# A change to a kernel

A Trainium2 kernel in raw Bass. Each change is traced through the code before it is run; then its result is given, and at the end why.

## The inputs

From the reference program:

~~~python
D_MODEL = 1024
BATCH = 1
SEQ = 1024
DEPTH = 2
CHUNK = 64
N_EVEN = (DEPTH + 1) // 2
N_ODD = DEPTH // 2
RMS_EPS = 1e-6
L2_EPS = 1e-6
F32 = jnp.float32
BRANCH_WIDTH = D_MODEL // 2
MIX_WIDTH = 2 * BRANCH_WIDTH
GDN_HEAD_DIM = 128
GDN_HEADS = BRANCH_WIDTH // GDN_HEAD_DIM
GDN_CONV = 4
SWA_HEAD_DIM = 64
SWA_Q_HEADS = BRANCH_WIDTH // SWA_HEAD_DIM
SWA_KV_HEADS = SWA_Q_HEADS // 4
SWA_KV_WIDTH = SWA_KV_HEADS * SWA_HEAD_DIM
SWA_WINDOW = 128
SWA_WINDOW_CHUNKS = SWA_WINDOW // CHUNK
REL_BUCKETS = 32
REL_MAX_DIST = SWA_WINDOW
S5_GROUP = 16
S5_GROUPS = BRANCH_WIDTH // S5_GROUP
S5_STATE = 64
RWKV_HEAD_DIM = 64
RWKV_HEADS = BRANCH_WIDTH // RWKV_HEAD_DIM
RWKV_DECAY_LORA = 64
RWKV_A_LORA = 64
RWKV_GN_EPS = 64e-5
RWKV_SHIFT_WIDTH = 3 * BRANCH_WIDTH + RWKV_DECAY_LORA + RWKV_A_LORA
EVEN_SIZES = (3 * BRANCH_WIDTH, GDN_HEADS, GDN_HEADS, BRANCH_WIDTH, BRANCH_WIDTH, SWA_KV_WIDTH, SWA_KV_WIDTH, BRANCH_WIDTH)
EVEN_COLS = sum(EVEN_SIZES)
~~~

The reference program's inputs, by name, type and shape:

~~~text
x: float32 [1, 1024, 1024]
even_norm: float32 [1, 1024]
even_w_in: float32 [1, 1024, 3336]
gdn_conv_w: float32 [1, 4, 1536]
gdn_a_log: float32 [1, 4]
gdn_dt_bias: float32 [1, 4]
gdn_out_norm: float32 [1, 128]
swa_q_norm: float32 [1, 64]
swa_k_norm: float32 [1, 64]
swa_sinks: float32 [1, 8]
even_w_out: float32 [1, 1024, 1024]
rel_bias: float32 [32, 8]
odd_norm: float32 [1, 1024]
odd_w_in: float32 [1, 1024, 3200]
s5_lambda_re: float32 [1, 32, 64]
s5_lambda_im: float32 [1, 32, 64]
s5_log_step: float32 [1, 32]
s5_b_re: float32 [1, 32, 64, 16]
s5_b_im: float32 [1, 32, 64, 16]
s5_c_re: float32 [1, 32, 16, 64]
s5_c_im: float32 [1, 32, 16, 64]
s5_d: float32 [1, 512]
s5_w_glu: float32 [1, 512, 1024]
rwkv_mu: float32 [1, 1664]
rwkv_w0: float32 [1, 512]
rwkv_w2: float32 [1, 64, 512]
rwkv_a0: float32 [1, 512]
rwkv_a2: float32 [1, 64, 512]
rwkv_k_k: float32 [1, 512]
rwkv_k_a: float32 [1, 512]
rwkv_r_k: float32 [1, 8, 64]
rwkv_ln_w: float32 [1, 512]
rwkv_ln_b: float32 [1, 512]
odd_w_out: float32 [1, 1024, 1024]
~~~

## The kernel

This version passes the check below. Parts that the changes do not touch are left out, as marked.

~~~python
from contextlib import ExitStack
import math
import numpy as np
import concourse.bass as bass
from concourse import mybir
F32 = mybir.dt.float32
F32R = mybir.dt.float32r
I32 = mybir.dt.int32
ALU = mybir.AluOpType
ACT = mybir.ActivationFunctionType
AX = mybir.AxisListType.X
D, T, P = 1024, 1024, 128
KT = D // P
NT = T // P
W = D // 2
WB = W // P
# ... lines 17 to 57 left out
    for at, n, scale, eps in ((0, 8, 1, 64 * RMS_EPS), (8, 2, 1 / 64, RMS_EPS), (10, 4, 128, 128 * L2_EPS), (14, 4, 1, L2_EPS)):
# ... lines 59 to 68 left out
class Core:
    def __init__(self, nc, ctx):
        self.nc, self.ctx = nc, ctx
        self.taken = []
        self.output_stored = [nc.alloc_semaphore(name=f"output_stored{i}") for i in range(3)]
        ctx.enter_context(nc.allow_non_contiguous_dma(reason="per-channel vectors"))
        self.base = -(-nc.sbuf_base // 64) * 64
# ... lines 76 to 101 left out
    def at(self, col, shape, rows=(0, P)):
        n = int(np.prod(shape))
        (lo, area), = [(lo, area) for lo, hi, area in self.areas if lo <= col and col + n <= hi]
        v = area[rows[0]:rows[1], col - lo:col - lo + n]
        if len(shape) == 1:
            return v
        names = "abcd"[:len(shape)]
        return v.rearrange(f"p ({' '.join(names)}) -> p {' '.join(names)}", **{x: s for x, s in zip(names[1:], shape[1:])})
# ... lines 110 to 113 left out
A_BIG = 4224
A_F = [20608 + 4096 * i for i in range(7)]
# ... lines 116 to 133 left out
def norm_transpose(co, tag, src, gain, ahead, first=None, kept=None, stored=()):
# ... lines 135 to 147 left out
    gained, summed, squared, rooted, inverted, scaled, turned, gained_x, high, low_even, low_odd, one_hot = (
# ... lines 149 to 252 left out
def project_ahead(co, tag, w, blocks, small=None):
    co.weights_in = [co.sem(f"{tag}_w{i}") for i in range(3)]
    co.small_in = co.sem(f"{tag}_small_in")
    loads = [(weight_slot(co, n), w[:, blocks[n][0]:blocks[n][0] + P].rearrange("(k p) n -> p k n", p=P), co.weights_in[n]) for n in range(3)]
# ... lines 257 to 278 left out
def side_by_side(co, *programs):
    of = lambda name: [program[name] for program in programs if name in program]
    with co.nc.Block() as block:
        @block.sync
        def _(sp):
            in_turn(sp, *of("sync"))
        @block.tensor
        def _(pe):
            in_turn(pe, *of("tensor"))
        @block.gpsimd
        def _(pool):
            in_turn(pool, *of("gpsimd"))
        @block.scalar
        def _(act):
            in_turn(act, *of("scalar"))
        @block.vector
        def _(dve):
            in_turn(dve, *of("vector"))
    for program in programs:
        co.release(program.get("old", ()))
# ... lines 299 to 305 left out
def project(co, tag, w, blocks, conv_w=None, small=None, mu=None, also=None, beside=None, glu=None):
# ... lines 307 to 322 left out
    cw_in, high, low, multiplied, evacuated, convolved, tanhed, finished, pads, dch = (
# ... lines 324 to 347 left out
    co.u_spilled, co.finished, co.small_out = spilled, finished, small_out
    co.convolved = convolved
    tmp_of = lambda n: tmp[0 if n in glu_no else post_no.get(n, 0) % 2]
    with nc.Block() as block:
# ... lines 352 to 373 left out
        def _(pe):
# ... lines 375 to 382 left out
            for n in range(NB):
# ... lines 384 to 388 left out
                pe.wait_ge(low, n + 1)
                if n >= 2 and n - 2 in evac_no:
                    pe.wait_ge(evacuated, evac_no[n - 2] + 1)
                if n in glu_no:
# ... lines 393 to 399 left out
                    if glu_no[n] == 0:
                        pe.wait_ge(glu["low"], WB)
# ... lines 402 to 422 left out
        def _(pool):
# ... lines 424 to 429 left out
            for n in range(NB):
                aside.upto(n - 0.5)
                pool.wait_ge(high, n + 1)
                nc.gpsimd.tensor_tensor(wl[n % 2], wr[n % NW], wh[n % 2].bitcast(F32), ALU.subtract).then_inc(low, 1)
# ... lines 434 to 436 left out
        def _(act):
            def high_part(n):
# ... lines 439 to 441 left out
                nc.scalar.activation(wh[n % 2], wr[n % NW], ACT.Copy).then_inc(high, 1)
# ... lines 443 to 464 left out
            for n, (col, kind, dst) in enumerate(blocks):
# ... lines 466 to 494 left out
                if n in post_no and n not in glu_no:
# ... lines 496 to 501 left out
                    nc.scalar.activation(t_, dst if kind == "conv" else out, ACT.Tanh).then_inc(tanhed, 1)
# ... lines 503 to 511 left out
        def _(dve):
# ... lines 513 to 522 left out
            for n, (col, kind, dst) in enumerate(blocks):
# ... lines 524 to 529 left out
                if kind == "shift":
                    link(nc.vector.tensor_tensor(dst, x[:, 3:3 + T], x[:, 4:4 + T], ALU.subtract))
                    nc.vector.scalar_tensor_tensor(dst, dst, mus[:, c:c + 1], x[:, 4:4 + T], ALU.mult, ALU.add).then_inc(convolved, 1)
                if kind == "conv":
# ... lines 534 to 536 left out
                    nc.vector.scalar_tensor_tensor(dst, x[:, 1:1 + T], cw[:, c, 0:1], dst, ALU.mult, ALU.add).then_inc(convolved, 1)
# ... lines 538 to 553 left out
def norm_blocks(co, tag, items, params, fetch=(), ahead=(), late=None, expand=None):
    nc = co.nc
    old = co.old_sems() if late is not None else []
    R, Q = 32, T // 4
    sq = [co.at(A_T + 1024 * i, (T,)) for i in range(3)]
    rows = co.at(A_T + 2048, (Q,))
    high, low = co.row_parts
# ... lines 561 to 566 left out
    paired, squared, summed, rooted, inverted, high_r, low_r, spread, normed, gated, fetched = (co.sem(f"{tag}_{x}") for x in (
# ... lines 568 to 570 left out
    gates = [n for n, item in enumerate(items) if item[3] is not None]
    with nc.Block() as block:
        if fetch or ahead:
            @block.sync
            def _(sp):
                for dst, src, sem in ahead:
                    sp.dma_start(dst, src).then_inc(sem, 16)
                if late is not None:
                    sp.dma_start(*late).then_inc(late_in, 16)
                for dst, src in fetch:
                    sp.dma_start(dst, src).then_inc(fetched, 16)
                if fetch:
                    sp.wait_ge(fetched, 16 * len(fetch))
        @block.scalar
        def _(act):
            for n, item in enumerate(items):
# ... lines 587 to 590 left out
                nc.scalar.activation(sq[n % 3], item[0], ACT.Square).then_inc(squared, 1)
# ... lines 592 to 594 left out
            for q, (_, of) in enumerate(quarters):
                nc.scalar.activation(high[:, of], rows, ACT.Copy, scale=own_quarter[:, q:q + 1]).then_inc(high_r, 1)
        @block.gpsimd
        def _(pool):
            for n in gates:
                pool.wait_ge(squared, n + 1)
# ... lines 601 to 603 left out
        def _(pe):
            for n, item in enumerate(items):
                pe.wait_ge(squared, n + 1)
# ... lines 607 to 623 left out
        def _(dve):
# ... lines 625 to 630 left out
            for q, (_, of) in enumerate(quarters):
                dve.wait_ge(high_r, q + 1)
                nc.vector.scalar_tensor_tensor(low[:, of], rows, own_quarter[:, q:q + 1], high[:, of].bitcast(F32), ALU.mult, ALU.subtract).then_inc(low_r, 1)
            for n, (x, group, gain, gate) in enumerate(items):
                dve.wait_ge(spread, n + 1)
                if gate is not None:
                    dve.wait_ge(gated, gates.index(n) + 1)
# ... lines 638 to 643 left out
    rows = slice(32 * b, 32 * b + 32)
    return nc.scalar.activation(dst[rows, first:first + 4, :], store[rows, first:first + 4, 32 * b:32 * b + 32], ACT.Copy)
def invert(co, tag, store, at, first_bank=0, four=False, pace=lambda t: t, paces={}, ready=None, free=None):
# ... lines 647 to 658 left out
    cleared, chain, x_ready, v_ready, zeroed, x_placed, v_placed, y_made, y_out, z_made, x10_out, z_out, yy_made, yy_out, zz_made, zz_out = (
        co.sem(f"{tag}_{x}") for x in ("cleared", "chain", "x_ready", "v_ready", "zeroed", "x_placed", "v_placed", "y_made", "y_out", "z_made",
                                       "x10_out", "z_out", "yy_made", "yy_out", "zz_made", "zz_out"))
    pace_of = lambda name: paces.get(name, pace)
    def gpsimd(pool):
# ... lines 664 to 667 left out
        nc.gpsimd.memset(v, 0.0).then_inc(cleared, 1)
        pool.wait_ge(cleared, 1)
        nc.gpsimd.memset(strided(v, 0, (B + 1, B)), 1.0).then_inc(cleared, 1)
# ... lines 671 to 673 left out
    def vector(dve):
# ... lines 675 to 678 left out
        if ready is not None:
            dve.wait_ge(*ready)
        link(nc.vector.transpose(strided(ub, 0, (1, B), (B, B)), strided(dc, 0, (1, B), (B, M))))
        dve.wait_ge(cleared, 2)
# ... lines 683 to 725 left out
    def scalar(act):
# ... lines 727 to 732 left out
        for h in range(2):
# ... lines 734 to 737 left out
            copy(ym[quarter[1], ms, :], bank(quarter[1], pair[h][0], 32), -1.0).then_inc(y_out, 1)
            copy(ym[quarter[3], ms, :], bank(quarter[3], pair[h][1], 32), -1.0).then_inc(y_out, 1)
# ... lines 740 to 747 left out
    def tensor(pe):
# ... lines 749 to 765 left out
        for h in range(2):
            yield step(35 + 2 * h)
            pe.wait_ge(x_ready, 1)
            if h and not four:
                pe.wait_ge(y_out, 2)
# ... lines 771 to 775 left out
        for h in range(2):
            yield step(40 + 3 * h)
            pe.wait_ge(v_ready, 1)
            pe.wait_ge(y_out, 4)
# ... lines 780 to 810 left out
    return dict(gpsimd=gpsimd, vector=vector, scalar=scalar, tensor=tensor, finished=finished, made=((zz_made, 4), (zz_out, 4)))
# ... lines 812 to 831 left out
def gdn_front(co, a_log, dt_bias):
# ... lines 833 to 848 left out
    rows = co.at(A_F[3] + 3072, (Q,))
    high, low = (co.rounded(f"k_rows_{n}", A_F[3] + 1024 * i, (T,)) for i, n in enumerate(("hi", "lo")))
# ... lines 851 to 859 left out
    loaded, on_act, on_dve, on_pe, squared, summed, rooted, inverted, high_r, low_r, spread, normed, cumulated, products, decayed, n_made, clipped, sliced, rowed, headed, dch = (
        co.sem(f"gdf_{x}") for x in ("loaded", "on_act", "on_dve", "on_pe", "squared", "summed", "rooted", "inverted", "high_r", "low_r", "spread", "normed",
                                     "cumulated", "products", "decayed", "n_made", "clipped", "sliced", "rowed", "headed", "dch"))
    co.n_sliced, co.n_made = sliced, n_made
# ... lines 864 to 867 left out
    def scalar(act):
        def square(n):
# ... lines 870 to 872 left out
            nc.scalar.activation(sq[n % 3], k[:, n, :], ACT.Square).then_inc(squared, 1)
# ... lines 874 to 899 left out
        for q, (_, of) in enumerate(quarters):
            nc.scalar.activation(high[:, of], rows, ACT.Copy, scale=own_quarter[:, q:q + 1]).then_inc(high_r, 1)
# ... lines 902 to 920 left out
    def tensor(pe):
        for n in range(HG):
            yield n + 2
            pe.wait_ge(squared, n + 1)
# ... lines 925 to 964 left out
    def vector(dve):
# ... lines 966 to 991 left out
        for q, (_, of) in enumerate(quarters):
            dve.wait_ge(high_r, q + 1)
            nc.vector.scalar_tensor_tensor(low[:, of], rows, own_quarter[:, q:q + 1], high[:, of].bitcast(F32), ALU.mult, ALU.subtract).then_inc(low_r, 1)
# ... lines 995 to 1010 left out
    return dict(sync=sync, scalar=scalar, tensor=tensor, vector=vector)
# ... lines 1012 to 1020 left out
    VN, R, S = co.at(G + 5120, (HG, P)), co.at(A_BIG + 15552, (HG, P)), co.at(A_T + 3072, (HG, P))
# ... lines 1022 to 1154 left out
    return dict(gpsimd=gpsimd, tensor=tensor, vector=vector, scalar=scalar)
def bias_beside(co, rel_bias, early):
# ... lines 1157 to 1160 left out
    co.skew = nc.dram_tensor("bias_by_query", (heads, 64 * 192), F32, kind="Internal").ap()
    tabled, hotted, tabulated, skewed = (co.sem(f"bias_{x}") for x in ("tabled", "hotted", "tabulated", "skewed"))
    def sync(sp):
        yield 3
        sp.dma_start(rb, rel_bias).then_inc(tabled, 16)
        loads = early(sp)
        due = next(loads)
        while due <= 6:
            yield due
            due = next(loads)
# ... lines 1171 to 1177 left out
        yield from loads
# ... lines 1179 to 1186 left out
    return dict(sync=sync, tensor=tensor, vector=vector)
# ... lines 1188 to 1193 left out
def swa_attend(co, sinks, zb, ahead):
# ... lines 1195 to 1207 left out
    scored, added, maxed, inverted, powered, normed, turned, pt_out, mixed, gated, dch = (
        co.sem(f"swa_{x}") for x in ("scored", "added", "maxed", "inverted", "powered", "normed", "turned", "pt_out", "mixed", "gated", "dch"))
# ... lines 1210 to 1212 left out
    def sync(sp):
# ... lines 1214 to 1222 left out
        for to, src, sem in ahead:
# ... lines 1224 to 1232 left out
    def tensor(pe):
# ... lines 1234 to 1238 left out
        for n in range(-1, steps + 1):
            if n >= 1:
# ... lines 1241 to 1251 left out
                last.then_inc(mixed, 1)
# ... lines 1253 to 1279 left out
    def vector(dve):
# ... lines 1281 to 1291 left out
        for n in range(-1, steps + 1):
            if n >= 1:
                yield 10 * n + 1
                dve.wait_ge(mixed, n)
# ... lines 1296 to 1320 left out
    def scalar(act):
# ... lines 1322 to 1327 left out
        for n in range(-1, steps):
# ... lines 1329 to 1332 left out
                nc.scalar.activation(es[i], es[i], ACT.Exp).then_inc(powered, 1)
                for m in range(C * WB):
                    nc.scalar.activation(sc[i][:, m, :], sc[i][:, m, :], ACT.Exp, bias=nm[i][:, m:m + 1], accum_out=sm[i][:, m:m + 1]).then_inc(powered, 1)
            if n >= 0:
                yield 10 * n + 7
                if n >= 2:
                    act.wait_ge(mixed, n - 1)
                for c in range(C):
                    act.wait_ge(turned, C * n + c + 1)
# ... lines 1342 to 1348 stand in the diff
    here = A_F[4]
    sq = [co.at(here + 1024 * i, (T,)) for i in range(N)]
    high, low = (co.rounded(f"eo_rows_{n}", here + 2048 + 1024 * i, (T,)) for i, n in enumerate(("hi", "lo")))
    rows = co.at(here, (Q,))
    scale, eps = (co.at(A_CST + C_PARAM + 2 + i, (1,)) for i in range(2))
    own_quarter = co.at(A_CST + C_QUARTER, (4,))
    quarters = [(slice(32 * q, 32 * q + 32), slice(Q * q, Q * q + Q)) for q in range(4)]
    squared, summed, rooted, inverted, high_r, low_r, spread, gated = (
        co.sem(f"eo_{n}") for n in ("squared", "summed", "rooted", "inverted", "high_r", "low_r", "spread", "gated"))
    normed = co.sem("eo_normed")
    def scalar(act):
        yield 1
        for n in range(N):
            nc.scalar.activation(sq[n], x[n], ACT.Square).then_inc(squared, 1)
# ... lines 1363 to 1367 left out
        for q, (_, of) in enumerate(quarters):
            nc.scalar.activation(high[:, of], rows, ACT.Copy, scale=own_quarter[:, q:q + 1]).then_inc(high_r, 1)
    def tensor(pe):
        yield 4
        for n in range(N):
            pe.wait_ge(squared, n + 1)
# ... lines 1374 to 1376 left out
        for n in range(N):
            yield 10.95 + 0.1 * n
            pe.wait_ge(low_r, 4)
            for h in range(2):
# ... lines 1381 to 1384 left out
                nc.tensor.matmul(co.ps[:, 6 + h, :], spreader, low[:, hs], start=True, stop=False)
                nc.tensor.matmul(co.ps[:, 6 + h, :], spreader, high[:, hs], start=False, stop=True).then_inc(spread, 1)
    def vector(dve):
        yield 3
        for n in range(2):
            dve.wait_ge(squared, n + 1)
# ... lines 1391 to 1396 left out
        for q, (_, of) in enumerate(quarters):
            dve.wait_ge(high_r, q + 1)
            nc.vector.scalar_tensor_tensor(low[:, of], rows, own_quarter[:, q:q + 1], high[:, of].bitcast(F32), ALU.mult, ALU.subtract).then_inc(low_r, 1)
        for n in range(2, N):
            dve.wait_ge(squared, n + 1)
            nc.vector.tensor_tensor(x[n], x[n], gate[n], ALU.mult).then_inc(gated, 1)
        yield 12
        for n in range(N):
            dve.wait_ge(gated, n + 1)
            for h in range(2):
                hs = slice(512 * h, 512 * h + 512)
# ... lines 1408 to 1414 stand in the diff
        mh[:len(split[0])], ml[:len(split[1])] = split
    split = len(split[0]) if split else 0
    wh, wl = co.xt
    wr = [co.at(w_at + 1024 * i, (D,)) for i in range(3)]
    rr = [co.at(A_T + 1024 * i, (D,)) for i in range(3)]
    w_rows = [slice(row, row + P) for row in rows]
    loaded = fetched or [co.sem(f"{tag}_w{i}") for i in range(3)]
    resin = [co.sem(f"{tag}_r{i}") for i in range(3)]
# ... lines 1423 to 1435 stand in the diff
        for k in range(KT):
# ... lines 1437 to 1442 stand in the diff
            sp.dma_start(wr[k % 3], w[w_rows[k], :]).then_inc(loaded[k % 3], 16)
            if k < 6 + split:
                sp.dma_start(rr[k - 3 - split], res[(k - 3 - split) * P:(k - 2 - split) * P, :]).then_inc(resin[k - 3 - split], 16)
        for t in range(NT):
            sp.wait_ge(added, t + 1)
            sp.dma_start(dst[t * P:(t + 1) * P, :], to[t]).then_inc(stored[t % 3], 16)
            if t + 3 < NT:
                if not keep:
                    sp.wait_ge(stored[t % 3], 16 * (t // 3 + 1))
                sp.dma_start(rr[t % 3], res[(t + 3) * P:(t + 4) * P, :]).then_inc(resin[t % 3], 16)
        if not keep:
            for i in range(3):
# ... lines 1455 to 1461 stand in the diff
                act.wait_ge(*ready[k])
            nc.scalar.activation(mh[k], mixed[k], ACT.Copy).then_inc(high_m, 1)
            act.wait_ge(loaded[k % 3], 16 * (k // 3 + 1))
            nc.scalar.activation(wh[:, slots[k], :], wr[k % 3], ACT.Copy).then_inc(high_w, 1)
        if keep:
            yield base + 40
            for t in range(NT - 1):
                act.wait_ge(added, t + 1)
                if t:
                    act.wait_ge(summed, t)
                nc.scalar.activation(junk, keep[t], ACT.Square, accum_out=ss[:, t:t + 1]).then_inc(summed, 1)
                act.wait_ge(squared, t + 1)
                nc.scalar.activation(sd[:, t:t + 1], ss[:, t:t + 1], ACT.Sqrt).then_inc(rooted, 1)
    def tensor(pe):
        def products(t, k):
            ts_ = slice(t * P, (t + 1) * P)
            for h in range(2):
                hs = slice(h * 512, (h + 1) * 512)
                last = three_passes(nc, co.ps[:, 2 * (t % 4) + h, :], (mh[k][:, ts_], ml[k][:, ts_]), (wh[:, slots[k], hs], wl[:, slots[k], hs]), k == 0, k == KT - 1)
# ... lines 1481 to 1497 stand in the diff
            pe.wait_ge(added, t - 3)
            for k in range(KT):
# ... lines 1500 to 1506 stand in the diff
            nc.vector.tensor_tensor(wl[:, slots[k], :], wr[k % 3], wh[:, slots[k], :].bitcast(F32), ALU.subtract).then_inc(low_w, 1)
        yield base + 40
        for t in range(NT):
            dve.wait_ge(multiplied, t + 1)
            dve.wait_ge(resin[t % 3], 16 * (t // 3 + 1))
            nc.vector.tensor_tensor(to[t], rr[t % 3], co.ps[:, 2 * (t % 4):2 * (t % 4) + 2, :].rearrange("p b n -> p (b n)"), ALU.add).then_inc(added, 1)
            if keep and t < NT - 1:
                dve.wait_ge(summed, t + 1)
                nc.vector.tensor_scalar(ss[:, t:t + 1], ss[:, t:t + 1], 1.0 / D, RMS_EPS, ALU.mult, ALU.add).then_inc(squared, 1)
                dve.wait_ge(rooted, t + 1)
                nc.vector.reciprocal(rs[:, t:t + 1], sd[:, t:t + 1]).then_inc(rated, 1)
    return dict(sync=sync, scalar=scalar, tensor=tensor, vector=vector)
def start(co):
    nc = co.nc
    co.constants_in, co.identity_in, set_ = co.sem("constants"), co.sem("identity"), co.sem("epsilons")
    co.xt = [co.rounded(f"xt_{n}", A_BIG + 8192 * i, (KT, T)) for i, n in enumerate(("hi", "lo"))]
    co.w_parts = [[co.rounded(f"w_{n}{i}", A_F[5] + 3072 + 2048 * m + 1024 * i, (KT, P)) for i in range(2)] for m, n in enumerate(("hi", "lo"))]
    co.small_parts = co.rounded("wsmall_parts", A_EARLY, (KT, 16))
    co.chunk_r = co.rounded("one_chunk", A_MISC + 992, (NT,))
    co.gc_rows = co.rounded("gc_rows", A_MISC + 864, (P,))
    co.gc_by_head = co.rounded("gc_by_head", A_BIG + 7744, (HG, P))
    co.row_parts = [co.rounded(f"rows_{n}", A_T + 1024 * i, (T,)) for i, n in enumerate(("hi", "lo"))]
    co.row_parts_big = [co.rounded(f"rows_big_{n}", A_BIG + 1024 * i, (T,)) for i, n in enumerate(("hi", "lo"))]
    co.row_parts_out = [co.rounded(f"rows_out_{n}", A_F[6] + 1024 * i, (T,)) for i, n in enumerate(("hi", "lo"))]
    co.two_pairs_r = co.rounded("two_pairs", A_T + 3632, (2, P))
    co.hot_r = co.rounded("one_hot", A_MISC + 832, (32,))
    co.pairs_r = co.rounded("pairs", A_T + 3072, (5, P))
    co.eps_at = {RMS_EPS: A_MISC + 568, GN_EPS: A_MISC + 569, 128 * L2_EPS: A_MISC + 570, 64 * RMS_EPS: A_MISC + 571}
# ... lines 1535 to 1539 left out
def even_layer(co, a, cst, x, dst):
# ... lines 1541 to 1547 left out
    zg = nc.dram_tensor("even_gates", (2 * WB, P, T), F32, kind="Internal").ap()
    blocks += [(EVEN["za"] + P * b, "gate", zg[b]) for b in range(WB)]
    blocks += [(EVEN["zb"] + P * b, "gate", zg[WB + b]) for b in range(WB)]
    kvb = nc.dram_tensor("even_keys", (2, P, T), F32, kind="Internal").ap()
# ... lines 1552 to 1554 left out
    qn, kn, on = (co.at(A_MISC + 560 + i, (1,)) for i in range(3))
# ... lines 1556 to 1563 left out
    norm_blocks(co, "eq", [(x_, 64, qn, None) for x_ in qb] + [(kb, 64, kn, None)] + [(x_, 128, 1.0, None) for x_ in q], 0, late=(kb, kvb[0]), expand=(co.gc_by_head, co.gc_rows),
                fetch=[(vb, kvb[1])] + [(zb[b], zg[WB + b]) for b in range(WB)] + [(za[b], zg[b]) for b in range(WB)])
    w_in = [co.sem(f"eout_w{k}", kept=True) for k in range(3)]
    w_ahead = [(co.at(A_F[3] + 1024 * k, (D,)), a["even_w_out"][0][W + k * P:W + (k + 1) * P, :], sem) for k, sem in enumerate(w_in)]
    side_by_side(co, swa_attend(co, a["swa_sinks"][0], co.at(A_F[6], (WB, T)), w_ahead), gdn_state(co))
    kept = [co.at(A_F[4 if t < 4 else 3] + 1024 * (t % 4), (D,)) for t in range(NT)]
    out_stored = [co.sem(f"eout_stored{i}", kept=True) for i in range(3)]
    cleared = clearing(co, at=100)
    normed, delta_normed = delta_norm(co, v, on, za)
    side_by_side(co, cleared, normed,
                 project_out(co, "eout", a["even_w_out"][0], zb + v, [A_F[0] + 1024 * k for k in range(KT)], [A_F[6] + 1024 * k for k in range(WB)] + [A_F[2] + 1024 * k for k in range(WB)],
                             x, dst, out_stored, NORM_PACES, {WB + b: (delta_normed, 2 * b + 2) for b in range(WB)}, (delta_normed, 2 * WB), A_F[3],
                             rows=[(W + k * P) % D for k in range(KT)], early=WB, fetched=w_in, keep=kept))
    return dict(kept=kept, stored=[(out_stored[i], 16 * len(range(i, NT, 3))) for i in range(3)])
SG, SP, SCH, SC8 = 32, 64, 16, 8
# ... lines 1579 to 1603 left out
        self.before = [[whole[:, 0:2, :], whole[:, 2:4, :]], half]
# ... lines 1605 to 1623 left out
    co.s5_loaded, co.b_in, co.d_in = (co.sem(f"s5_{x}", kept=True) for x in ("loaded", "b_in", "d_in"))
# ... lines 1625 to 1638 left out
    co.c_in = co.sem("s5_c_in")
    return [(co.s5.cnat[i][:, :, d, :], a[f"s5_c_{name}"][0].rearrange("g c p -> (g c) p").rearrange("(n q) p -> q n p", q=P), co.c_in)
            for i, name in enumerate(("re", "im")) for d in range(2)]
def s5_beside(co, a, u5, y5, ahead):
# ... lines 1643 to 1648 left out
    co.r7_loads = 16 * len(ahead)
    (step_out, rates, grown, angles, turned_angles, c_turned, c_taken, bp_made, ck_made, bp_turned, bp_taken, zeroed, k_made, k_out, placed,
     fed, scanned, made, y_out, cubed, tanhed, gelu, high, low, dch, ahead_in) = (co.sem(f"s5_{x}") for x in (
         "step_out", "rates", "grown", "angles", "turned_angles", "c_turned", "c_taken", "bp_made", "ck_made", "bp_turned", "bp_taken",
         "zeroed", "k_made", "k_out", "placed", "fed", "scanned", "made", "y_out", "cubed", "tanhed", "gelu", "high", "low", "dch", "ahead_in"))
    gelu_in, u_in, y_stored = ([co.sem(f"s5_{x}{b}") for b in range(WB)] for x in ("gelu_in", "u_in", "y_stored"))
    co.r7_loaded = ahead_in
    wide = lambda x, n: x.rearrange("p a (o c) -> p a o c", o=1).to_broadcast([P, NPAIR, n, SCH])
    deep = lambda x, n: x.rearrange("p a (k o) -> p a k o", o=1).to_broadcast([P, NPAIR, n, SCH])
    def sync(sp):
# ... lines 1659 to 1674 left out
        sp.wait_ge(made, 8)
# ... lines 1676 to 1680 left out
        for dst, src in ahead:
            sp.dma_start(dst, src).then_inc(ahead_in, 16)
        yield 29
        sp.wait_ge(ahead_in, 16 * len(ahead))
# ... lines 1685 to 1689 left out
    def scalar(act):
# ... lines 1691 to 1715 left out
        def store_y(b):
            us = s.us[b % 2].rearrange("p (m g) t -> p m g t", g=2)
            for g in range(2):
                act.wait_ge(made, 2 * b + g + 1)
                nc.scalar.activation(us[:, :, g, :], co.ps[:, 4 + g, :].rearrange("p (m t) -> p m t", m=4), ACT.Copy).then_inc(y_out, 1)
            act.wait_ge(y_out, 2 * b + 2)
# ... lines 1722 to 1726 left out
        def high_of(b):
            act.wait_ge(gelu, b + 1)
            nc.scalar.activation(s.y_high[b], s.y[b], ACT.Copy).then_inc(high, 1)
# ... lines 1730 to 1757 left out
    def tensor(pe):
# ... lines 1759 to 1771 left out
        def kernels(b):
# ... lines 1773 to 1777 left out
            if b >= 2:
                pe.wait_ge(y_out, 2 * (b - 1))
# ... lines 1780 to 1795 left out
        def outputs(b):
# ... lines 1797 to 1799 left out
            if b == WB - 1:
                pe.wait_ge(y_out, 2 * b)
# ... lines 1802 to 1805 left out
            for m in range(4):
                for i in range(2):
                    for g in range(2):
                        rows = slice(64 * g, 64 * g + 64)
                        last = nc.tensor.matmul(out(g, m), s.ck[i][rows, 4 * b + m, 1:9, :].rearrange("p k c -> p (k c)"), s.before[i][m // 2][rows, m % 2, :], start=False, stop=m == 3 and i == 1)
                        if m == 3 and i == 1:
                            last.then_inc(made, 1)
# ... lines 1813 to 1840 left out
    def vector(dve):
# ... lines 1842 to 1903 left out
        for at, powers in ((4, (1, 2, 4)), (5, (8, 16)), (6, (32,)), (7, (64,))):
# ... lines 1905 to 1917 left out
        def scan(b):
# ... lines 1919 to 1927 left out
            for m in range(4):
                keep = mag8[:, 4 * b + m:4 * b + m + 1].to_broadcast([P, P])
# ... lines 1930 to 1935 left out
            if b:
                dve.wait_ge(made, 2 * b)
# ... lines 1938 to 1957 left out
        def low_of(b):
            dve.wait_ge(high, b + 1)
            tt(s.y_low[b], s.y[b], s.y_high[b].bitcast(F32), ALU.subtract).then_inc(low, 1)
# ... lines 1961 to 1983 left out
    return dict(sync=sync, gpsimd=gpsimd, scalar=scalar, tensor=tensor, vector=vector), dict(x=(s.y_high, s.y_low), low=low)
# ... lines 1985 to 2016 left out
def clearing(co, at=-2, done=None):
    old = co.old_sems() if done is None else co.done_sems(*done)
    def gpsimd(pool):
        yield at
        co.clear(pool, old)
    return dict(gpsimd=gpsimd, old=old)
def beside_preparation(d):
    return dict(
# ... lines 2025 to 2027 left out
        vector=dict(start=0, scan=(d, d + 6), centre=(d + 2, d + 8), keys=(d + 4, d + 10), root=d + 12, low=d + 13.5, decay=(d + 15, d + 18.5), normal=(d + 16.5, d + 17.5),
                    second=(d + 22, d + 25), late=(d + 23.5, d + 26.5), kept=lambda c: d + 30.5 + c))
BESIDE_GLU = dict(
# ... lines 2031 to 2033 left out
    vector=dict(start=24, scan=(24.75, 25.5), centre=(25, 25.5), keys=(25, 25.5), root=25.75, low=26, decay=(26, 27), normal=(26.75, 26.75),
                second=(27, 27.5), late=(27, 27.5), kept=lambda c: 29))
def r7_prepare(co, x, paces):
# ... lines 2037 to 2050 left out
    rows = co.at(A_T + 3336, (Q,))
    high, low = x.row_parts
# ... lines 2053 to 2057 left out
    def tensor(pe):
        at = paces["tensor"]
        for j in range(2):
# ... lines 2061 to 2069 left out
            for h in range(2):
                for part in range(2):
                    rows_ = slice(64 * part, 64 * part + 64)
                    last = nc.tensor.matmul(banks(2 * j + part)[:, h, :], x.w2a2[rows_, cols], x.wa[rows_, h * 512:(h + 1) * 512], start=True, stop=True)
                    if h:
                        last.then_inc(made, 1)
        yield at["sums"]
        pe.wait_ge(tanhed, 2 if half else 3)
        for j in range(2):
            pe.wait_ge(squared, j + 1)
# ... lines 2080 to 2117 left out
    def scalar(act):
        at = paces["scalar"]
# ... lines 2120 to 2126 left out
        for j in range(2):
            yield at["gates"][j]
            for part, (out, bias) in enumerate(((x.lw[j], "w0"), (x.b[:, j, :], "a0"))):
                act.wait_ge(made, 2 * j + part + 1)
# ... lines 2131 to 2134 left out
            nc.scalar.activation(x.b[:, j, :], x.b[:, j, :], ACT.Copy, bias=0.5, scale=0.5).then_inc(mixed, 1)
            act.wait_ge(mixed, 2 * j + 1)
            nc.scalar.activation(x.late[j], x.b[:, j, :], ACT.Identity, bias=c_("omka", j), scale=c_("k_a", j)).then_inc(mixed, 1)
            nc.scalar.activation(x.kk[:, j, :], x.k[:, j, :], ACT.Copy, scale=c_("k_k", j)).then_inc(kk_raw, 1)
            nc.scalar.activation(sq[j], x.k[:, j, :], ACT.Square, scale=c_("k_k", j)).then_inc(squared, 1)
# ... lines 2140 to 2142 left out
        for j in range(2):
            if j:
                yield at["high"]
                act.wait_ge(inverted, 1)
                for q, (_, of) in enumerate(quarters):
                    nc.scalar.activation(high[:, of], rows, ACT.Copy, scale=own_quarter[:, q:q + 1]).then_inc(high_r, 1)
# ... lines 2149 to 2163 left out
        at = paces["gpsimd"]
# ... lines 2165 to 2184 left out
    def vector(dve):
        link = Chain(dve, dch)
        tt, ts = nc.vector.tensor_tensor, nc.vector.tensor_scalar
        at = paces["vector"]
# ... lines 2189 to 2200 left out
        for j in range(2):
# ... lines 2202 to 2212 left out
            dve.wait_ge(squared, j + 1)
            dve.wait_ge(mixed, 2 * j + 2)
# ... lines 2215 to 2236 left out
        for q, (_, of) in enumerate(quarters):
            dve.wait_ge(high_r, q + 1)
            nc.vector.scalar_tensor_tensor(low[:, of], rows, own_quarter[:, q:q + 1], high[:, of].bitcast(F32), ALU.mult, ALU.subtract).then_inc(low_r, 1)
# ... lines 2240 to 2263 left out
    return dict(tensor=tensor, scalar=scalar, gpsimd=gpsimd, vector=vector)
def r7_state_sems(co):
    return {y: co.sem(f"r7s_{y}") for y in ("zeroed", "turned", "tok_out", "pairs_made", "kept", "rs", "r_out", "solved", "sa_out", "ys", "y_out", "grown", "added", "updated", "squared")}
def r7_state(co, x, base, sems, ready=()):
# ... lines 2268 to 2273 left out
    S = co.at(A_T + 2048 + 256 * half, (2, P))
    zeroed, turned, tok_out, pairs_made, kept, rs, r_out, solved, sa_out, ys, y_out, grown, added, updated, squared = sems.values()
# ... lines 2276 to 2285 left out
    def tensor(pe):
# ... lines 2287 to 2318 left out
        for c in range(NT):
# ... lines 2320 to 2340 left out
            if c == 0:
                for inverse in ready:
                    pe.wait_ge(*inverse)
# ... lines 2344 to 2351 left out
            if N or c:
                pe.wait_ge(y_out, N + c)
# ... lines 2354 to 2373 left out
    def vector(dve):
        def keep(c, j):
# ... lines 2376 to 2380 left out
        yield base - 7 if half else -1
        keep(0, 0)
        yield base - 4 if half else -1
        keep(0, 1)
        for c in range(NT):
            yield base + 10 * c + 1
# ... lines 2387 to 2390 left out
            if c + 1 < NT:
                yield base + 10 * c + 3
                keep(c + 1, 0)
                yield base + 10 * c + 6
                keep(c + 1, 1)
            if c + 1 == NT:
                break
            yield base + 10 * c + 7
# ... lines 2399 to 2404 left out
    def scalar(act):
# ... lines 2406 to 2410 left out
        yield base - 8 if half else -1
        take(0, 0)
        yield base - 5 if half else -1
        take(0, 1)
        for c in range(NT):
            if c + 1 < NT:
                yield base + 10 * c + 2
                take(c + 1, 0)
            yield base + 10 * c + 4
# ... lines 2420 to 2423 left out
            if c + 1 < NT:
                yield base + 10 * c + 5
                take(c + 1, 1)
            yield base + 10 * c + 8
            act.wait_ge(ys, N + c + 1)
            nc.scalar.activation(x.ysq[:, :, c * P:(c + 1) * P], out, ACT.Square).then_inc(squared, 1)
            nc.scalar.activation(x.kk[:, :, c * P:(c + 1) * P], out, ACT.Copy).then_inc(y_out, 1)
    return dict(gpsimd=gpsimd, tensor=tensor, vector=vector, scalar=scalar)
def gates_of(co, gates, base, free):
    gates_in = co.sem("r7_gates_in")
    def sync(sp):
        yield base
        sp.wait_ge(*free)
        for half in range(2):
            x = R7(co, half)
            for j in range(2):
                sp.dma_start(x.zd[:, j, :], gates[WB + x.b0 + j]).then_inc(gates_in, 16)
        sp.wait_ge(gates_in, 16 * 4)
    co.gates_in = gates_in
    return dict(sync=sync)
def r7_finish(co, x, gated, first_bank, pace, after=None):
    nc = co.nc
    half, Q = x.half, T // 4
    rows = co.at(A_T + 3336, (Q,))
    high, low = x.finish_rows
# ... lines 2449 to 2454 left out
    co.finish_done, co.finish_scaled, co.finish_summed = done, scaled, summed
    def tensor(pe):
        yield pace(0)
        if after is not None:
            pe.wait_ge(*after)
# ... lines 2460 to 2463 left out
        for j in range(2):
# ... lines 2465 to 2468 left out
            for h in range(2):
                hs = slice(512 * h, 512 * h + 512)
                nc.tensor.matmul(spread_to[:, h, :], pairs[:, j, :], low[:, hs], start=True, stop=False)
                last = nc.tensor.matmul(spread_to[:, h, :], pairs[:, j, :], high[:, hs], start=False, stop=True)
            last.then_inc(spread, 1)
    def scalar(act):
# ... lines 2475 to 2479 left out
        for q, (_, of) in enumerate(quarters):
            nc.scalar.activation(high[:, of], rows, ACT.Copy, scale=own_quarter[:, q:q + 1]).then_inc(high_r, 1)
    def vector(dve):
# ... lines 2483 to 2488 left out
        for q, (_, of) in enumerate(quarters):
            dve.wait_ge(high_r, q + 1)
            nc.vector.scalar_tensor_tensor(low[:, of], rows, own_quarter[:, q:q + 1], high[:, of].bitcast(F32), ALU.mult, ALU.subtract).then_inc(low_r, 1)
        for j in range(2):
# ... lines 2493 to 2501 left out
            if gated is not None:
                dve.wait_ge(*gated)
            nc.vector.tensor_tensor(x.r[:, j, :], x.zd[:, j, :], y, ALU.mult).then_inc(done, 1)
    return dict(vector=vector, scalar=scalar, tensor=tensor)
def split_ahead(co, w, rows, mixed, mh, ml, wr, loads, loaded, base):
    nc = co.nc
    wh, wl = co.xt
    done, summed = co.finish_done, co.finish_summed
    high_m, low_m, high_w, low_w, fetched = (co.sem(f"oa_{x}") for x in ("high_m", "low_m", "high_w", "low_w", "fetched"))
    N = len(mixed)
    def sync(sp):
        yield base + 1
        sp.wait_ge(summed, 1)
        for k, sem in enumerate(loaded):
            sp.dma_start(wr[k], w[rows[k]:rows[k] + P, :]).then_inc(sem, 16)
        for dst, src in loads:
            sp.dma_start(dst, src).then_inc(fetched, 16)
        sp.wait_ge(fetched, 16 * len(loads))
    def scalar(act):
        for k in range(N):
            yield base + 72.5 + 3 * k
            act.wait_ge(done, k + 1)
            nc.scalar.activation(mh[k], mixed[k], ACT.Copy).then_inc(high_m, 1)
            yield base + 74.5 + 3 * k
            act.wait_ge(loaded[k], 16)
            nc.scalar.activation(wh[:, k, :], wr[k], ACT.Copy).then_inc(high_w, 1)
    def vector(dve):
        for k in range(N):
            yield base + 73.2 + 3 * k
            dve.wait_ge(high_m, k + 1)
            nc.vector.tensor_tensor(ml[k], mixed[k], mh[k].bitcast(F32), ALU.subtract).then_inc(low_m, 1)
# ... lines 2533 to 2539 stand in the diff
    y5 = nc.dram_tensor("y_by_chunk", (W, SC8, P), F32, kind="Internal").ap()
    zg = nc.dram_tensor("odd_gates", (2 * WB, P, T), F32, kind="Internal").ap()
    oc = nc.dram_tensor("s5_out", (WB, P, T), F32, kind="Internal").ap()
    r, k, v, zc = ([co.at(A_F[i] + T * b, (T,)) for b in range(WB)] for i in (1, 2, 3, 0))
    at = lambda name, b: ODD[name] + P * b
    blocks = [(at("u", b), "turned", u5[b * P:(b + 1) * P, :, :].rearrange("p j c -> p (j c)")) for b in range(WB)]
    blocks += [(at("zc", b), "turned_gate", zg[b]) for b in range(WB)] + [(at("zd", b), "gate", zg[WB + b]) for b in range(WB)]
    blocks += [(at("r", b), "shift", r[b]) for b in range(WB)] + [(ODD["wa"], "shift", co.at(A_F[4], (T,)))]
    first, second = R7(co, 0), R7(co, 1)
    blocks += [(at("k", b), "shift", k[b]) for b in range(WB)] + [(at("v", b), "shift", (v[:3] + [second.v3_made])[b]) for b in range(WB)]
    blocks += [(P * b, "glu", oc[b]) for b in range(WB)]
    first_load = len(co.taken)
    loads = project_ahead(co, "op", a["odd_w_in"][0], blocks) + s5_ahead(co, a)
    last_load = len(co.taken)
    norm_transpose(co, "on", x, a["odd_norm"][0], loads, **tiles)
    cleared = clearing(co, at=2.5, done=(first_load, last_load))
    s5, gelu = s5_beside(co, a, u5, y5, r7_ahead(co, a))
    project(co, "op", a["odd_w_in"][0], blocks, mu=a["rwkv_mu"][0], beside=together(s5, r7_prepare(co, first, BESIDE_GLU), cleared),
            glu=dict(w=a["s5_w_glu"][0], gate=zg, x=gelu["x"], low=gelu["low"]))
    co.release(cleared["old"])
    side_by_side(co, clearing(co, at=4), invert(co, "ri0", first.n_st, R7_INVERT[0]), r7_prepare(co, second, beside_preparation(33)))
    w_out = a["odd_w_out"][0]
    rows = [W, W + P, 0, P, 2 * P, 3 * P, W + 2 * P, W + 3 * P]
    s5_out = [co.at(A_F[4] + 3072, (T,)), co.at(A_BIG + 14336, (T,)), co.at(A_BIG + 15360, (T,)), zc[3]]
    mixed = r[:2] + s5_out + r[2:]
    high_at = [A_F[2] + 1024 * k for k in range(KT)]
    low_at = [A_F[1], A_F[1] + 1024] + [A_F[0] + 1024 * k for k in range(4)] + [A_F[1] + 2048, A_F[1] + 3072]
    high, low = ([co.rounded(f"oa_m{n}{k}", at[k], (T,)) for k in range(2)] for n, at in (("h", high_at), ("l", low_at)))
    w_in = [co.sem(f"oout_w{k}", kept=True) for k in range(3)]
    cleared = clearing(co, at=4)
    inverse = invert(co, "ri1", second.n_st, R7_INVERT[1], pace=lambda t: 1.4 * t)
    sems = r7_state_sems(co)
# ... lines 2572 to 2584 stand in the diff
          "rwkv_a2", "rwkv_k_k", "rwkv_k_a", "rwkv_r_k", "rwkv_ln_w", "rwkv_ln_b", "odd_w_out"]
def build(nc, a, cst, out):
    with ExitStack() as ctx:
        co = Core(nc, ctx)
        h = nc.dram_tensor("h_between_layers", (T, D), F32, kind="Internal").ap()
        start(co)
        tiles = even_layer(co, a, cst, a["x"][0], h)
        odd_layer(co, a, h, out[0], tiles)
def kernel(**inputs):
# ... lines 2594 to 2600 left out
    out = nc.dram_tensor("out", (1, T, D), F32, kind="ExternalOutput").ap()
# ... lines 2602 to 2604 left out
~~~

## The check

Each version is built for the chip and then run in the instruction-level simulator with its race detector on. The run must end, and the outputs must be finite and agree with the reference within bounds. A version can fail by a data race, a semaphore race, a deadlock, NaN or inf, wrong values, a read of memory that it has not written, or a refusal by the build. The simulator fills memory that was never written with NaN and refuses most reads of bytes that still belong to an earlier tile.

## Change 1, to the kernel above

~~~diff
--- before.py
+++ after.py
@@ -1342,7 +1342,7 @@
                     nc.scalar.activation(pt[n % 2][:, WB * c:WB * c + WB, :], banks[:, WB * c:WB * c + WB, :], ACT.Copy).then_inc(pt_out, 1)
     return dict(sync=sync, gpsimd=gpsimd, tensor=tensor, vector=vector, scalar=scalar)
 NORM_PACES = dict(scalar=(0, 0.5, 4, 7), tensor=(3, 8, 10, 11), vector=(1, 2, 5, 7))
-FINISH_PACES = dict(scalar=(0, 0, 0.2, 2.7, 5, 7), tensor=(0.1, 1, 4.5, 7, 8, 9), vector=(0, 0, 0.7, 3, 6.6, 9.6))
+FINISH_PACES = dict(scalar=(0, 0, 0.2, 2.7, 5, 7), tensor=(0.1, 0.11, 4.5, 7, 8, 9), vector=(0, 0, 0.7, 3, 6.6, 9.6))
 def delta_norm(co, x, gain, gate):
     nc = co.nc
     Q, N = T // 4, WB
@@ -1408,7 +1408,7 @@
                 dve.wait_ge(spread, 2 * n + h + 1)
                 nc.vector.scalar_tensor_tensor(x[n][:, hs], x[n][:, hs], gain, co.ps[:, 6 + h, :], ALU.mult, ALU.mult).then_inc(normed, 1)
     return dict(scalar=scalar, tensor=tensor, vector=vector), normed
-def project_out(co, tag, w, mixed, hi_at, lo_at, res, dst, stored, paces, ready, freed, w_at, rows, early, fetched=False, fetch={}, keep=None, split=(), slots=range(KT)):
+def project_out(co, tag, w, mixed, hi_at, lo_at, res, dst, stored, paces, ready, freed, w_at, rows, early, fetched=False, fetch={}, keep=None, split=(), slots=range(KT), begin=0, split_made=(), banks_free=None):
     nc = co.nc
     mh, ml = ([co.rounded(f"{tag}_{n}{k}", at[k], (T,)) for k in range(KT)] for n, at in (("mh", hi_at), ("ml", lo_at)))
     if split:
@@ -1423,13 +1423,15 @@
     mixed_in = {k: co.sem(f"{tag}_mixed_in{k}") for k in fetch}
     high_w, high_m, low_w, low_m, multiplied, added = (
         co.sem(f"{tag}_{x}") for x in ("high_w", "high_m", "low_w", "low_m", "multiplied", "added"))
-    base = 20
+    base = begin + 20
     to = keep or [rr[t % 3] for t in range(NT)]
     junk = co.at(A_F[5] + 3072, (D,))
     ss, sd, rs = (co.at(A_MISC + 8 + 8 * i, (NT,)) for i in range(3))
     summed, squared, rooted, rated = (co.sem(f"{tag}_{x}") for x in ("summed", "squared", "rooted", "rated"))
     def sync(sp):
-        yield 0
+        yield begin
+        if banks_free is not None:
+            sp.wait_ge(*banks_free)
         if not fetched:
             for k in range(3):
                 sp.dma_start(wr[k], w[w_rows[k], :]).then_inc(loaded[k], 16)
@@ -1437,6 +1439,8 @@
             if k in fetch:
                 sp.dma_start(*fetch[k]).then_inc(mixed_in[k], 16)
             if 3 <= k < 3 + split:
+                if split_made:
+                    sp.wait_ge(split_made[1], k - 2)
                 sp.dma_start(wr[k % 3], w[w_rows[k], :]).then_inc(loaded[k % 3], 16)
         for k in range(3 + split, KT):
             sp.wait_ge(low_w, k - 2 - split)
@@ -1455,7 +1459,7 @@
                 sp.wait_ge(stored[i], 16 * len(range(i, NT, 3)))
     def scalar(act):
         for k in range(split, KT):
-            yield paces["scalar"][k] if k < early else base + k
+            yield begin + paces["scalar"][k] if k < early else base + k
             if k in fetch:
                 act.wait_ge(mixed_in[k], 16)
             if k in ready:
@@ -1481,17 +1485,22 @@
             if k == KT - 1:
                 last.then_inc(multiplied, 1)
         for k in range(KT):
-            yield paces["tensor"][k] if k < early else base + 2 + k
+            yield begin + paces["tensor"][k] if k < early else base + 2 + k
             if k == early:
                 pe.wait_ge(*freed)
                 for k_ in range(early):
                     products(3, k_)
+            if k < split and split_made:
+                pe.wait_ge(split_made[0], k + 1)
+                pe.wait_ge(split_made[1], k + 1)
             if k >= split:
                 pe.wait_ge(low_m, k + 1 - split)
                 pe.wait_ge(low_w, k + 1 - split)
             for t in range(3 if k < early else 4):
                 if t and k < early:
-                    yield paces["tensor"][k] + 0.1 * t
+                    yield begin + paces["tensor"][k] + 0.1 * t
+                if k == 0 and t == 2 and banks_free is not None:
+                    pe.wait_ge(*banks_free)
                 products(t, k)
         yield base + 40
         for t in range(4, NT):
@@ -1500,7 +1509,7 @@
                 products(t, k)
     def vector(dve):
         for k in range(split, KT):
-            yield paces["vector"][k] if k < early else base + k
+            yield begin + paces["vector"][k] if k < early else base + k
             dve.wait_ge(high_m, k + 1 - split)
             nc.vector.tensor_tensor(ml[k], mixed[k], mh[k].bitcast(F32), ALU.subtract).then_inc(low_m, 1)
             dve.wait_ge(high_w, k + 1 - split)
@@ -2533,7 +2542,7 @@
             yield base + 75 + 3 * k
             dve.wait_ge(high_w, k + 1)
             nc.vector.tensor_tensor(wl[:, k, :], wr[k], wh[:, k, :].bitcast(F32), ALU.subtract).then_inc(low_w, 1)
-    return dict(sync=sync, scalar=scalar, vector=vector)
+    return dict(sync=sync, scalar=scalar, vector=vector, made=(low_m, low_w))
 def odd_layer(co, a, x, dst, tiles):
     nc = co.nc
     u5 = nc.dram_tensor("u_by_chunk", (W, SC8, P), F32, kind="Internal").ap()
@@ -2572,13 +2581,13 @@
     state, next_state = r7_state(co, first, 0, sems), r7_state(co, second, 80, sems, inverse["made"])
     gates = gates_of(co, zg, 80, inverse["made"][0])
     finish = r7_finish(co, first, (co.gates_in, 64), 0, lambda t: 85 + 3.4 * t, after=(sems["squared"], NT))
-    side_by_side(co, cleared, state, inverse, gates, next_state, finish,
-                 split_ahead(co, w_out, rows, r[:2], high, low, [co.at(A_F[4] + 1024 * i, (D,)) for i in range(3)], [(s5_out[b], oc[b]) for b in range(1)], w_in, 80))
-    cleared, finish = clearing(co, at=100), r7_finish(co, second, None, 6, lambda t: t)
-    side_by_side(co, cleared, finish,
+    ahead = split_ahead(co, w_out, rows, r[:2], high, low, [co.at(A_F[4] + 1024 * i, (D,)) for i in range(3)], [(s5_out[b], oc[b]) for b in range(1)], w_in, 80)
+    last_finish = r7_finish(co, second, None, 6, lambda t: 160 + max(t, 0.15), after=(sems["squared"], 2 * NT))
+    side_by_side(co, cleared, state, inverse, gates, next_state, finish, ahead, last_finish,
                  project_out(co, "oout", w_out, mixed, high_at, low_at, x, dst,
                              co.output_stored, FINISH_PACES, {6 + j: (co.finish_done, j + 1) for j in range(2)}, (co.finish_scaled, 2), A_F[4],
-                             rows=rows, early=6, fetched=w_in, fetch={2 + b: (s5_out[b], oc[b]) for b in range(1, WB)}, split=(high, low), slots=(0, 1, 2, 3, 6, 7, 4, 5)))
+                             rows=rows, early=6, fetched=w_in, fetch={2 + b: (s5_out[b], oc[b]) for b in range(1, WB)}, split=(high, low), slots=(0, 1, 2, 3, 6, 7, 4, 5),
+                             begin=160, split_made=ahead["made"], banks_free=(sems["y_out"], 2 * NT)))
 INPUTS = ["x", "even_norm", "even_w_in", "gdn_conv_w", "gdn_a_log", "gdn_dt_bias", "gdn_out_norm", "swa_q_norm", "swa_k_norm",
           "swa_sinks", "even_w_out", "rel_bias", "odd_norm", "odd_w_in", "s5_lambda_re", "s5_lambda_im", "s5_log_step",
           "s5_b_re", "s5_b_im", "s5_c_re", "s5_c_im", "s5_d", "s5_w_glu", "rwkv_mu", "rwkv_w0", "rwkv_w2", "rwkv_a0",
~~~

### Trace

1. Hunks in order.
 - `FINISH_PACES` tensor entry 1 goes from 1 to 0.11.
 - `project_out` gains `begin`, `split_made` and `banks_free`; `base = begin + 20`.
 - `sync` yields `begin` and waits on `banks_free`. For k = 3, 4 it waits on `split_made[1]` before refilling `wr[k % 3]`.
 - Scalar, tensor and vector paces shift by `begin`. Tensor waits on `split_made` for k < 2, and on `banks_free` at k = 0, t = 2 (banks 4, 5).
 - `split_ahead` also returns `made=(low_m, low_w)`.
 - `odd_layer` merges two blocks into one. The second `clearing` goes, and so does the block boundary before `project_out` and the second `r7_finish`. `last_finish` gets `after=(sems["squared"], 2 * NT)`.

2. Name binding. `ahead = split_ahead(...)` runs before `last_finish = r7_finish(...)`, so its `co.finish_done` and `co.finish_summed` are the first half's. `project_out` is called after `last_finish`, so `ready` for k = 6, 7 and `freed` use the second half's semaphores. Both bindings are the intended ones.

3. Pace order on PE. Project k = 0 runs at 160.1, 160.2, 160.3; k = 1 at 160.11, 160.21, 160.31; `last_finish` starts at 160 + max(0, 0.15) = 160.15. The value 160.11 is smaller than the 160.3 before it, so k = 1 is due as soon as k = 0 ends. The body of `in_turn` is left out; the generator order itself keeps k = 1 after k = 0, and `start` on k = 0 still comes first for each bank.

4. Do the first products read finished split parts? PE waits `split_made[0] >= k + 1` and `split_made[1] >= k + 1`. `split_ahead` increments `low_m` and `low_w` once per k, for k = 0, 1. At k = 1 both reach 2. `low_m` follows `high_m`, and `low_w` follows `high_w`. This replaces the boundary for `mh`, `ml`, `wh` and `wl` of k = 0, 1.

5. Refill of `wr`. k = 3: `sp.wait_ge(split_made[1], 1)`, then a write to `wr[0]`; the last reader, the `wl[:, 0, :]` subtraction, carries that increment. k = 4: value 2, `wr[1]`. k = 5: `low_w >= 1` of `project_out`, which belongs to k = 2 and `wr[2]`. The `loaded` values are 16 from `split_ahead` and 32 after the refill. ScalarE waits 16 for k = 2 and 32 for k = 3, 4, 5. These agree.

6. PSUM. t = 0 uses banks 0, 1, t = 1 uses 2, 3, t = 2 uses 4, 5. `last_finish` has first bank 6. The t = 2 products wait `y_out >= 16`, which is two halves of NT = 8. t = 3 waits for `finish_scaled >= 2` at k = 6. At t = 0 the earlier users of banks 0, 1 include the first finish; its vector work is due near 85 + 3.4 × 9.6 = 117.6, ahead of `low_m` at 153.2 on the in-order VectorE queue, and PE has waited for `low_m`. The state's bank map is left out, so banks 2 and 3 are not settled beyond PE standing behind the `squared >= 16` wait.

7. Gates of the second half. `last_finish` has `gated=None`, yet reads `x.zd`. `gates_of` issues 2 × 2 DMAs for both halves on one semaphore, total 64, and the first finish's `dve.wait_ge(*gated)` waits for 64 on VectorE. The later VectorE read follows that wait in program order. Closed by `(co.gates_in, 64)`.

8. `mixed` operands. `mixed = r[:2] + s5_out + r[2:]`, so:
 - k = 0, 1: `r[0]`, `r[1]`, handled by `split_ahead`.
 - k = 2: `s5_out[0]`, at `A_F[4] + 3072`.
 - k = 3, 4, 5: `s5_out[1..3]`.
 - k = 6, 7: `r[2]`, `r[3]`, guarded by `ready`.
 The `fetch` map is `{2 + b: ... for b in range(1, WB)}`, with keys 3, 4, 5. So k = 2 gets no `mixed_in` semaphore.

9. Who fills `s5_out[0]`? `split_ahead` receives `[(s5_out[b], oc[b]) for b in range(1)]` and its `sync` issues `sp.dma_start(dst, src).then_inc(fetched, 16)`, then `sp.wait_ge(fetched, 16 * len(loads))`. Only SP waits on this `fetched`, at 16. Before the change, the end of the block came between that wait and `project_out`.

10. Who reads it? The first trip of the project's scalar program is k = split = 2, at 160 + 0.2. The test `if k in fetch` is false and `if k in ready` is false. The next instruction is `nc.scalar.activation(mh[k], mixed[k], ACT.Copy)`. The wait on `loaded[2]` stands after it and concerns the weights. No wait on `fetched` stands on this path.

11. Can an earlier wait carry SP's knowledge to ScalarE?
 - `split_ahead.scalar` waits `done` (VectorE) and `loaded[0]`, `loaded[1]`. Those two DMAs are issued before the `s5_out[0]` DMA. The Trainium skill's DMA page says DMAs on one queue are not ordered in completion, and the completion semaphore is what orders them.
 - `gates_in` belongs to DMAs issued at pace 80, before SP's program at 81 that issues this load. VectorE's wait on it carries nothing about `s5_out[0]`.
 - SP's first signals after its `fetched` wait are project loads at 160: `mixed_in[3]` and later, and the refill of `loaded[0]` to 32. ScalarE waits for these only at k = 3 and after, past the k = 2 read.
 - `state`, `inverse` and the finishes have no `sync` program in their returned dictionaries. PE and VectorE learn of SP only through loads.
 - `banks_free` runs from ScalarE to SP, the wrong direction.
 No printed edge leads from the DMA's completion to the activation. The other k = 2 reader, VectorE's `ml[2]` subtraction, waits on `high_m`, which comes from that same unguarded activation.

12. Would it be late in time? The load is issued after `summed >= 1` of the first finish and the read comes much later by pace, so the values may well be right in a timed run. The detector looks for ordering rather than elapsed time. The pair is a DMA write and a ScalarE read of the same 1024 columns in all partitions.

13. Other merged resources. `rr[0..2]` at `A_T .. A_T + 3072` are refilled only after `banks_free` and `low_w >= 1`, which places them after the state's last output copy. `rows` at `A_T + 3336` lies beyond `rr`. `last_finish` writes its rows after PE's wait for `squared`, behind the first finish on the same queues. No deadlock appears: `y_out` reaches 16 without the project programs, and `low_m`/`low_w` of `split_ahead` need only `done` and loads issued by SP at 81. Semaphores of the preparation block stay held longer; the printed names in the merged block stay below the 256 on the core, of which some are reserved.

14. Weighing. The certain fault on the printed lines is the missing order between the `s5_out[0]` load and the k = 2 split on ScalarE: the removed block boundary was its only guard, and `split_made` covers `low_m` and `low_w` alone. It holds on every schedule and is not a hang. The forecast is a data race in SBUF at `A_F[4] + 3072`.

Verdict before the run: it fails with a data race (chance of passing: 10 in 100).

### Result

The version failed with a data race.

~~~text
RaceCondition: Single-core race (core 0)
READ(features_51) without proper synchronization with prior op WRITE(features_51) that updates oa_fetched to 16, but this READ only waited on oa_fetched >= 0 since its last clear or decrement (164 increments before that are not counted). The prior op is SDMA packets on HWDGE queue of SP (qSPDynamicHW) engines 0,1,2,3,4,5,6,7,8,9,10,11,12,13,14,15 (#191 on engine 0).
Prior Instruction I-9724 :  SP DMACopy out=[dt.float32@features_51_set+19456:[[28672, 128], [1, 1024]]] in=[dt.float32@s5_out_set:[[1024, 128], [1, 1024]]] queue=qSPDynamicHW mode=Copy oob_is_err=True cce_op=AluOpType.bypass single_packet=False ant_dge_precooked=True  update:S[oa_fetched]+=16
Current Instruction I-11611 : ACT Activation out=[dt.float32r@oout_mh2_9697_set:[[1024, 128], [1, 1024]]] in=[dt.float32@features_51_set+19456:[[28672, 128], [1, 1024]], 0, 1, 0] func=ActivationFunctionType.Copy  update:S[oout_high_m]++1
~~~

## Trying a fix

Steps 9 to 11 found it: I-11611, the `oout_mh2` activation, reads `s5_out[0]` (`features_51_set+19456`) with `oa_fetched` counted at 0, while I-9724 raises it to 16. ScalarE needs that wait; handing it over through `ready` for k = 2 orders `ml[2]` too.

~~~diff
--- before.py
+++ after.py
@@ -2543,5 +2543,5 @@
             dve.wait_ge(high_w, k + 1)
             nc.vector.tensor_tensor(wl[:, k, :], wr[k], wh[:, k, :].bitcast(F32), ALU.subtract).then_inc(low_w, 1)
-    return dict(sync=sync, scalar=scalar, vector=vector, made=(low_m, low_w))
+    return dict(sync=sync, scalar=scalar, vector=vector, made=(low_m, low_w), landed=(fetched, 16 * len(loads)))
 def odd_layer(co, a, x, dst, tiles):
     nc = co.nc
@@ -2586,5 +2586,5 @@
     side_by_side(co, cleared, state, inverse, gates, next_state, finish, ahead, last_finish,
                  project_out(co, "oout", w_out, mixed, high_at, low_at, x, dst,
-                             co.output_stored, FINISH_PACES, {6 + j: (co.finish_done, j + 1) for j in range(2)}, (co.finish_scaled, 2), A_F[4],
+                             co.output_stored, FINISH_PACES, {2: ahead["landed"], **{6 + j: (co.finish_done, j + 1) for j in range(2)}}, (co.finish_scaled, 2), A_F[4],
                              rows=rows, early=6, fetched=w_in, fetch={2 + b: (s5_out[b], oc[b]) for b in range(1, WB)}, split=(high, low), slots=(0, 1, 2, 3, 6, 7, 4, 5),
                              begin=160, split_made=ahead["made"], banks_free=(sems["y_out"], 2 * NT)))
~~~

ScalarE now waits for `oa_fetched` at 16, the full count of the one load, before it reads `mixed[2]`; VectorE follows through `high_m`. SP issues that load after `summed`, which needs nothing from the project programs, so no cycle arises. The remaining risk is another ordering that the removed block boundary supplied, likely over `mh[2]`, `wh` or the second finish's scratch, whose other users are partly left out. The pass is favoured, not certain. Chance of passing: 72 in 100.

The patched version passed the check.

The pass confirms that the missing wait on `oa_fetched` was the fault and the check found no second one in the one-block version; the patched version was not run on a chip. The patch cures it and keeps the merged block and the early load. Widening `fetch` to `range(WB)`, and dropping the early load, would likely mend it too, but it gives up that load.

## Why change 1 failed

The deciding rule comes from the message and the Trainium skill's DMA page: only the full completion count shows that a DMA's data has landed, and each engine that reads the data needs an order after that count. A wait on SP orders what SP does next; it orders another engine only if that engine waits for something that follows the wait on SP. Before the change, the end of the block carried SP's wait to ScalarE.

On a chip. Yield paces set issue order, not time. A chip has no such order either and could read stale columns; the long gap makes that unlikely (not run).

The trace in hindsight. The trace's forecast was right. Steps 8 to 11 decided it.

Step 6 is unsupported in "near 85 + 3.4 × 9.6 = 117.6": 9.6 stands in `FINISH_PACES`, which goes to `project_out`, while the finish's own vector paces are left out. At k = 0, `act.wait_ge(done, k + 1)` before `high_m`, then `low_m`, gives the order it wanted for the first `done` only; the second needs VectorE's queue order, which rests on those left-out paces.

Steps 3 and 6 leaned on left-out lines (`in_turn`, the state's banks). The pass of the patched version settles in the simulator the doubts about banks 0 to 3, `rr` and deadlock.

To carry over. When two blocks are merged, list every DMA of the first block, above all those whose completion only the issuing engine waits for, and check that each engine that reads or overwrites its destination in the second is ordered after that completion, for example by its own wait on the semaphore or through an engine that has waited.
